# Rewrite of the output tail: residual add, final RMS norm and stores, with scratch moved to the load pool and one more warm-up matmul

A Trainium2 kernel in Tile, reviewed for correctness before it was run.

## The reference

~~~python
import jax, jax.numpy as jnp
from jax import lax
import numpy as np
D_MODEL = 1024
BATCH = 1
SEQ = 256
DEPTH = 1
HEAD_DIM = 64
CONV_WIDTH = D_MODEL // 4
RET_WIDTH = D_MODEL // 4
ATT_WIDTH = D_MODEL // 2
MIX_WIDTH = CONV_WIDTH + RET_WIDTH + ATT_WIDTH
RET_HEADS = RET_WIDTH // HEAD_DIM
ATT_HEADS = ATT_WIDTH // HEAD_DIM
CONV_K = 31
RET_CHUNK = 128
MOBA_BLOCK = 256
MOBA_TOPK = 3
Q_CHUNK = 32
RMS_EPS = 1e-6
LN_EPS = 1e-5
NEG = -1e30
IN_SIZES = (CONV_WIDTH, CONV_WIDTH, CONV_WIDTH,
            RET_WIDTH, RET_WIDTH, RET_WIDTH, RET_WIDTH,
            ATT_WIDTH, ATT_WIDTH, ATT_WIDTH, ATT_WIDTH)
IN_WIDTH = sum(IN_SIZES)
SPLIT_POINTS = tuple(int(s) for s in np.cumsum(IN_SIZES)[:-1])
kernel_name = "hymba_conv_retention_moba_hybrid"
def rmsnorm(x, g):
    xf = x.astype(jnp.float32)
    y = xf * lax.rsqrt(jnp.mean(xf * xf, axis=-1, keepdims=True) + RMS_EPS)
    return (y * g.astype(jnp.float32)).astype(x.dtype)
def split_heads(t, n_heads):
    b, s, _ = t.shape
    return t.reshape(b, s, n_heads, -1).transpose(0, 2, 1, 3)
def merge_heads(t):
    b, n, s, d = t.shape
    return t.transpose(0, 2, 1, 3).reshape(b, s, n * d)
def conformer_conv(val, glu_gate, conv_w, conv_b, ln_g, ln_b, pw_w, pw_b):
    u = val * jax.nn.sigmoid(glu_gate)
    y = lax.conv_general_dilated(u, conv_w[:, None, :], window_strides=(1,),
                                 padding=[(CONV_K - 1, 0)],
                                 dimension_numbers=('NWC', 'WIO', 'NWC'),
                                 feature_group_count=CONV_WIDTH) + conv_b
    yf = y.astype(jnp.float32)
    mu = jnp.mean(yf, axis=-1, keepdims=True)
    var = jnp.mean(jnp.square(yf - mu), axis=-1, keepdims=True)
    yn = ((yf - mu) * lax.rsqrt(var + LN_EPS) * ln_g + ln_b).astype(val.dtype)
    return jax.nn.silu(yn) @ pw_w + pw_b
def retention(q, k, v):
    out_dtype = q.dtype
    q, k, v = (t.astype(jnp.float32) for t in (q, k, v))
    b, h, s, d = q.shape
    c = RET_CHUNK
    n = s // c
    k = k * (d ** -0.5)
    log_g = jnp.log(1.0 - jnp.exp2(-5.0 - jnp.arange(h, dtype=jnp.float32)))
    i = jnp.arange(c, dtype=jnp.float32)
    diff = i[:, None] - i[None, :]
    dec = jnp.where(diff >= 0, jnp.exp(log_g[:, None, None] * jnp.maximum(diff, 0.0)), 0.0)
    qc = q.reshape(b, h, n, c, d)
    kc = k.reshape(b, h, n, c, d)
    vc = v.reshape(b, h, n, c, d)
    scores = jnp.einsum('bhnid,bhnjd->bhnij', qc, kc) * dec[None, :, None]
    intra = jnp.einsum('bhnij,bhnje->bhnie', scores, vc)
    zeta = jnp.exp(log_g[:, None] * (c - 1 - i))
    kv = jnp.einsum('bhnjd,bhnje->nbhde', kc * zeta[None, :, None, :, None], vc)
    g_chunk = jnp.exp(log_g * c)[None, :, None, None]
    def step(state, kv_n):
        return kv_n + g_chunk * state, state
    _, r_prev = lax.scan(step, jnp.zeros((b, h, d, d), jnp.float32), kv)
    xi = jnp.exp(log_g[:, None] * (i + 1.0))
    cross = jnp.einsum('bhnid,nbhde->bhnie', qc, r_prev) * xi[None, :, None, :, None]
    o = (intra + cross).reshape(b, h, s, d)
    mu = jnp.mean(o, axis=-1, keepdims=True)
    var = jnp.mean(jnp.square(o - mu), axis=-1, keepdims=True)
    return ((o - mu) * lax.rsqrt(var + LN_EPS)).astype(out_dtype)
def moba_attention(q, k, v):
    out_dtype = q.dtype
    q, k, v = (t.astype(jnp.float32) for t in (q, k, v))
    b, h, s, d = q.shape
    blk = MOBA_BLOCK
    nblk = -(-s // blk)
    sp = nblk * blk
    kpad = jnp.pad(k, ((0, 0), (0, 0), (0, sp - s), (0, 0)))
    vpad = jnp.pad(v, ((0, 0), (0, 0), (0, sp - s), (0, 0)))
    kb = kpad.reshape(b, h, nblk, blk, d)
    vb = vpad.reshape(b, h, nblk, blk, d)
    scale = d ** -0.5
    slopes = jnp.exp2(-8.0 * (jnp.arange(h, dtype=jnp.float32) + 1.0) / h)
    k_mean = jnp.mean(kb, axis=3)
    gate = jnp.einsum('bhsd,bhnd->bhsn', q, k_mean)
    q_blk = jnp.arange(s) // blk
    past = jnp.arange(nblk)[None, :] < q_blk[:, None]
    gate = jnp.where(past[None, None], gate, NEG)
    topk = min(MOBA_TOPK, nblk)
    _, sel = lax.top_k(gate, topk)
    bi = jnp.arange(b)[:, None, None, None]
    hi = jnp.arange(h)[None, :, None, None]
    n_chunks = s // Q_CHUNK
    def body(ci):
        t0 = ci * Q_CHUNK
        qc = lax.dynamic_slice_in_dim(q, t0, Q_CHUNK, axis=2)
        ic = lax.dynamic_slice_in_dim(sel, t0, Q_CHUNK, axis=2)
        t = (t0 + jnp.arange(Q_CHUNK)).astype(jnp.float32)
        j = t0 // blk
        k_sel = kb[bi, hi, ic]
        v_sel = vb[bi, hi, ic]
        s_sel = jnp.einsum('bhcd,bhckld->bhckl', qc, k_sel) * scale
        pos_sel = (ic[..., None] * blk + jnp.arange(blk)).astype(jnp.float32)
        bias_sel = -slopes[None, :, None, None, None] * (t[None, None, :, None, None] - pos_sel)
        valid = (ic < j)[..., None]
        l_sel = jnp.where(valid, s_sel + bias_sel, NEG).reshape(b, h, Q_CHUNK, topk * blk)
        k_own = lax.dynamic_slice_in_dim(kpad, j * blk, blk, axis=2)
        v_own = lax.dynamic_slice_in_dim(vpad, j * blk, blk, axis=2)
        s_own = jnp.einsum('bhcd,bhld->bhcl', qc, k_own) * scale
        pos_own = (j * blk + jnp.arange(blk)).astype(jnp.float32)
        dist = t[:, None] - pos_own[None, :]
        l_own = jnp.where((dist >= 0)[None, None],
                          s_own - slopes[None, :, None, None] * dist[None, None], NEG)
        p = jax.nn.softmax(jnp.concatenate([l_sel, l_own], axis=-1), axis=-1)
        p_sel = p[..., :topk * blk].reshape(b, h, Q_CHUNK, topk, blk)
        p_own = p[..., topk * blk:]
        return (jnp.einsum('bhckl,bhckld->bhcd', p_sel, v_sel)
                + jnp.einsum('bhcl,bhld->bhcd', p_own, v_own))
    out = lax.map(body, jnp.arange(n_chunks))
    out = out.transpose(1, 2, 0, 3, 4).reshape(b, h, s, d)
    return out.astype(out_dtype)
def setup_inputs(seed: int = 0) -> dict:
    key = jax.random.key(seed)
    ks = jax.random.split(key, 12)
    f32 = jnp.float32
    x = jax.random.normal(ks[0], (BATCH, SEQ, D_MODEL), f32)
    norm_g = 1.0 + 0.05 * jax.random.normal(ks[1], (DEPTH, D_MODEL), f32)
    w_in = jax.random.normal(ks[2], (DEPTH, D_MODEL, IN_WIDTH), f32) * D_MODEL ** -0.5
    conv_w = jax.random.normal(ks[3], (DEPTH, CONV_K, CONV_WIDTH), f32) * CONV_K ** -0.5
    conv_b = 0.02 * jax.random.normal(ks[4], (DEPTH, CONV_WIDTH), f32)
    conv_ln_g = 1.0 + 0.05 * jax.random.normal(ks[5], (DEPTH, CONV_WIDTH), f32)
    conv_ln_b = 0.02 * jax.random.normal(ks[6], (DEPTH, CONV_WIDTH), f32)
    conv_pw_w = jax.random.normal(ks[7], (DEPTH, CONV_WIDTH, CONV_WIDTH), f32) * CONV_WIDTH ** -0.5
    conv_pw_b = 0.02 * jax.random.normal(ks[8], (DEPTH, CONV_WIDTH), f32)
    w_out = jax.random.normal(ks[9], (DEPTH, MIX_WIDTH, D_MODEL), f32) * MIX_WIDTH ** -0.5
    final_g = 1.0 + 0.05 * jax.random.normal(ks[10], (D_MODEL,), f32)
    return {"x": x, "norm_g": norm_g, "w_in": w_in, "conv_w": conv_w, "conv_b": conv_b,
            "conv_ln_g": conv_ln_g, "conv_ln_b": conv_ln_b, "conv_pw_w": conv_pw_w,
            "conv_pw_b": conv_pw_b, "w_out": w_out, "final_g": final_g}
def reference(x, norm_g, w_in, conv_w, conv_b, conv_ln_g, conv_ln_b, conv_pw_w, conv_pw_b,
              w_out, final_g):
    for layer in range(DEPTH):
        hn = rmsnorm(x, norm_g[layer])
        proj = hn @ w_in[layer]
        (a_val, a_glu, a_gate, r_q, r_k, r_v, r_gate,
         m_q, m_k, m_v, m_gate) = jnp.split(proj, SPLIT_POINTS, axis=-1)
        y_a = conformer_conv(a_val, a_glu, conv_w[layer], conv_b[layer], conv_ln_g[layer],
                             conv_ln_b[layer], conv_pw_w[layer], conv_pw_b[layer])
        y_a = y_a * jax.nn.silu(a_gate)
        y_r = merge_heads(retention(split_heads(r_q, RET_HEADS), split_heads(r_k, RET_HEADS),
                                    split_heads(r_v, RET_HEADS)))
        y_r = y_r * jax.nn.silu(r_gate)
        y_m = merge_heads(moba_attention(split_heads(m_q, ATT_HEADS), split_heads(m_k, ATT_HEADS),
                                         split_heads(m_v, ATT_HEADS)))
        y_m = y_m * jax.nn.silu(m_gate)
        y = jnp.concatenate([y_a, y_r, y_m], axis=-1) @ w_out[layer]
        x = x + y
    return rmsnorm(x, final_g)
_drawn_inputs = setup_inputs
def setup_inputs(seed=0):
    import zlib
    import numpy as np
    out = dict(_drawn_inputs(seed))
    spreads = {}
    factors = {'conv_b': 8.0, 'conv_ln_g': 5.448, 'conv_ln_b': 8.0, 'conv_pw_b': 8.0}
    for name, (base, spread) in spreads.items():
        noise = np.random.default_rng([zlib.crc32(name.encode()), seed]).standard_normal(out[name].shape)
        drawn = base * np.exp(spread * noise) if base else spread * noise
        out[name] = __import__('jax').numpy.asarray(drawn.astype(out[name].dtype))
    for name, factor in factors.items():
        out[name] = (out[name] * factor).astype(out[name].dtype)
    return out
~~~

## The kernel before

This version passed the check below.

~~~python
from contextlib import ExitStack
import numpy as np
import concourse.bass as bass
import concourse.tile as tile
from concourse import mybir
from concourse.masks import make_identity
from concourse._compat import with_exitstack
F32 = mybir.dt.float32
BF16 = mybir.dt.bfloat16
F32R = mybir.dt.float32r
AF = mybir.ActivationFunctionType
ALU = mybir.AluOpType
PSUM = bass.MemoryType.PSUM
P = 128
SEQ = 256
D = 1024
KC = D // P
HD = 64
TAPS = 31
RET_HEADS = 4
ATT_HEADS = 8
GW = 512
WARM = 8
RAW, PARTS = 7, 8
SPLIT_AHEAD, LOAD_AHEAD = 4, 6
ON_DVE = set(range(11))
A_VAL, A_GLU, A_GATE, R_Q, R_K, R_V, R_GATE, M_Q, M_K, M_V, M_GATE = (
    0, 256, 512, 768, 1024, 1280, 1536, 1792, 2304, 2816, 3328)
FIRST = [(A_VAL, P), (A_GLU, P), (A_VAL + P, P), (A_GLU + P, P), (R_V, 256), (R_GATE, 256)]
STEPS = ["rq0", "rk0", "rq1", "rk1", "ag0", "ag1"] + [f"mv{i}" for i in range(4)] + \
    [f"mg{i}" for i in range(4)] + ["mq0", "pw"] + [f"{a}{i}" for i in range(4) for a in ("mq", "mk")][1:]
SLOT = {"rq": R_Q, "rk": R_K, "ag": A_GATE, "mg": M_GATE, "mq": M_Q, "mk": M_K}
ROW = {"mv": M_V}
CH = 32
FILL = {"rq0": 4, "rk0": 5, "rq1": 4, "rk1": 4, "ag0": 4, "ag1": 5, "mv0": 5, "mv1": 5, "mv2": 5, "mv3": 5, "mg0": 5,
        "mg1": 5, "mg2": 6}
@with_exitstack
def hybrid(ctx: ExitStack, tc: tile.TileContext, xt, xn, wi, wo, taps, pw, fg, dec, bias, out):
    nc = tc.nc
    const = ctx.enter_context(tc.tile_pool(name="const", bufs=1))
    rawp = ctx.enter_context(tc.tile_pool(name="rawp", bufs=RAW))
    hlp = ctx.enter_context(tc.tile_pool(name="hlp", bufs=PARTS))
    work = ctx.enter_context(tc.tile_pool(name="work", bufs=2))
    psum = ctx.enter_context(tc.tile_pool(name="psum", bufs=6, space=PSUM))
    accp = ctx.enter_context(tc.tile_pool(name="accp", bufs=2, space=PSUM))
    ctx.enter_context(tc.manual_schedule())
    def bank(name):
        return psum.tile([P, 512], F32, name=name, tag="ps")
    def side(name):
        return accp.tile([P, 512], F32, name=name, tag="acc")
    w_of = lambda n: nc.const_aps.tensor(1.0, [P, n], BF16)
    p_warm = side("p_warm")
    for _ in range(WARM):
        nc.tensor.matmul(p_warm, w_of(P), w_of(512), start=True, stop=True)
    tiny = const.tile([P, 2], F32, name="tiny")
    nc.gpsimd.memset(tiny, 0.0)
    nc.scalar.activation(tiny[:, 1:2], tiny[:, 0:1], AF.Sigmoid)
    mhalf = const.tile([P, 8], F32, name="mhalf")
    nc.gpsimd.memset(mhalf, -0.5)
    ident = const.tile([P, P], F32, name="ident")
    make_identity(nc, ident)
    u = const.tile([P, 2, TAPS - 1 + SEQ], F32, name="u")
    nc.gpsimd.memset(u[:, :, :TAPS - 1], 0.0)
    units = []
    for k in range(KC):
        for i in range(2 if k < 2 else 1):
            n = GW if k < 2 else 2 * GW
            units.append((wi, k * 2 * GW + i * GW, n, f"g{k}_{i}"))
    ROWS = len(units)
    at_step, off = {}, KC * 2 * GW
    for name in STEPS:
        at_step[name] = len(units)
        if name == "pw":
            units.append((pw, 0, 512, name))
        else:
            units.append((wi, off, 2 * GW, name))
            off += 2 * GW
    WO = len(units)
    units += [(wo, h * KC * GW + 2 * i * GW, 2 * GW, f"o{h}_{i}") for i in range(4) for h in range(2)]
    raws, parts = {}, {}
    def load(j):
        src, off, n, name = units[j]
        raws[j] = rawp.tile([P, 1024], F32, name="raw_" + name, tag="raw")[:, :n]
        nc.sync.dma_start(out=raws[j], in_=src[:, off:off + n])
    def high(j):
        n, name = units[j][2:]
        hi = hlp.tile([P, 1024], F32R, name="hi_" + name, tag="hi")[:, :n]
        lo = hlp.tile([P, 1024], F32R, name="lo_" + name, tag="lo")[:, :n]
        nc.scalar.copy(out=hi, in_=raws[j])
        parts[j] = hi, lo
    def low(j):
        hi, lo = parts[j]
        eng = nc.vector if j in ON_DVE else nc.gpsimd
        eng.tensor_tensor(out=lo, in0=raws.pop(j), in1=hi.bitcast(F32), op=ALU.subtract)
    at = {"load": 0, "split": 0}
    def ahead(j):
        while at["load"] < min(len(units), j + LOAD_AHEAD + 1) or at["split"] < min(len(units), j + SPLIT_AHEAD + 1):
            if at["split"] < min(at["load"], j + SPLIT_AHEAD + 1) and at["load"] - at["split"] >= RAW - 1 or \
                    at["load"] >= min(len(units), j + LOAD_AHEAD + 1):
                high(at["split"])
                low(at["split"])
                at["split"] += 1
            else:
                load(at["load"])
                extra.get(at["load"], lambda: None)()
                at["load"] += 1
    xt_sb = const.tile([P, CH + KC * SEQ], F32, name="xt_sb", tag="xt_dec")
    xh = const.tile([P, KC, SEQ], F32R, name="xh")
    xl = const.tile([P, KC, SEQ], F32R, name="xl")
    xn_sb = const.tile([P, 2, D], F32, name="xn_sb")
    ch = const.tile([P, CH], F32, name="ch")
    cb = [ch[:, 8 + c:9 + c] for c in range(2)]
    lng = [ch[:, 10 + c:11 + c] for c in range(2)]
    lnb = [ch[:, 12 + c:13 + c] for c in range(2)]
    pwb = [ch[:, 14 + c:15 + c] for c in range(2)]
    tp = const.tile([P, 2, TAPS], F32, name="tp")
    dec_sb = const.tile([P, RET_HEADS, 384], F32, name="dec_sb", tag="xt_dec")
    bias_sb = {0: const.tile([P, 4, 384], F32, name="bias0")}
    fg_sb = const.tile([P, D], F32, name="fg_sb")
    def load_x(k):
        a, b = (0 if k == 0 else CH + k * SEQ), CH + (k + 1) * SEQ
        nc.sync.dma_start(out=xt_sb[:, a:b], in_=xt[:, a:b])
    def load_fg():
        nc.sync.dma_start(out=fg_sb, in_=bass.AP(tensor=fg.tensor, offset=fg.offset, ap=[[0, P], [1, D]]))
    def load_bias(i):
        if i:
            bias_sb[i] = const.tile([P, 4, 384], F32, name="bias1", tag="xt_dec")
        nc.sync.dma_start(out=bias_sb[i], in_=bias[:, 4 * i:4 * i + 4])
    extra = {ROWS + 1: lambda: nc.sync.dma_start(out=tp, in_=taps),
             ROWS + 3: lambda: nc.sync.dma_start(out=dec_sb, in_=dec),
             ROWS + 9: lambda: load_bias(0),
             ROWS + 13: lambda: load_bias(1),
             WO + 7: load_fg}
    def x_chunk(k):
        src, g = xt_sb[:, CH + k * SEQ:CH + (k + 1) * SEQ], xt_sb[:, k:k + 1]
        if k == 0:
            nc.vector.tensor_scalar(xh[:, k], src, g, None, op0=ALU.mult)
        else:
            nc.scalar.activation(xh[:, k], src, AF.Copy, scale=g)
        nc.vector.scalar_tensor_tensor(xl[:, k], src, g, xh[:, k].bitcast(F32), op0=ALU.mult, op1=ALU.subtract)
    def rsqrt(dst, src, n, mul, add):
        t = work.tile([P, 8], F32, name="rs_t", tag="rs_t")[:, :n]
        nc.vector.tensor_scalar(t, src, mul, add, op0=ALU.mult, op1=ALU.add)
        nc.gpsimd.tensor_tensor(out=dst, in0=t, in1=mhalf[:, :n], op=ALU.pow)
    ss = const.tile([P, 2], F32, name="ss")
    rstd = const.tile([P, 2], F32, name="rstd")
    rb_sb = const.tile([P, SEQ], F32, name="rb_sb")
    def square(b):
        junk = work.tile([P, D], BF16, name="junk", tag="junk", bufs=1)
        nc.scalar.activation(junk, xn_sb[:, b], AF.Square, accum_out=ss[:, b:b + 1])
    def mm3(p, lh, ll, rh, rl, first, last):
        nc.tensor.matmul(p, lh, rh, start=first, stop=False)
        nc.tensor.matmul(p, ll, rh, start=False, stop=False)
        return nc.tensor.matmul(p, lh, rl, start=False, stop=last)
    pa = [bank(f"p_a{i}")[:, :SEQ] for i in range(4)]
    pv = [bank("p_rv0"), side("p_rv1")]
    def first_block(k, pieces):
        for w, part in ((0, 0), (0, 1), (1, 0)):
            for i, hi, lo in pieces:
                wt, xs = lo if w else hi, xl if part else xh
                flags = dict(start=(k == 0 and w == 0 and part == 0), stop=(k == KC - 1 and w == 1))
                if i == 0:
                    for c in range(4):
                        nc.tensor.matmul(pa[c], wt[:, c * P:(c + 1) * P], xs[:, k], **flags)
                else:
                    for b in range(2):
                        nc.tensor.matmul(pv[b], xs[:, k, b * P:(b + 1) * P], wt, **flags)
    j = 0
    load_x(0)
    for k in range(KC):
        mine = [j, j + 1] if k < 2 else [j]
        for m in mine:
            load(m)
        if k < KC - 1:
            load_x(k + 1)
        if k in (3, 5):
            nc.sync.dma_start(out=xn_sb[:, k // 4], in_=xn[:, k // 4])
        high(mine[0])
        x_chunk(k)
        low(mine[0])
        for m in mine[1:]:
            high(m)
            low(m)
        if k in (5, 6):
            square(k - 5)
        if k == 6:
            rsqrt(rstd, ss, 2, 1.0 / D, 1e-6)
        if k < 2:
            for i, m in enumerate(mine):
                first_block(k, [(i, *parts.pop(m))])
        else:
            hi, lo = parts.pop(j)
            first_block(k, [(i, hi[:, i * GW:(i + 1) * GW], lo[:, i * GW:(i + 1) * GW]) for i in range(2)])
        j += len(mine)
    nc.vector.tensor_copy(out=ch, in_=xt_sb[:, :CH])
    at["load"] = at["split"] = ROWS
    ahead(ROWS - 1)
    rb = side("p_rb")
    for b in range(2):
        nc.tensor.matmul(rb[:, b * P:(b + 1) * P], rstd[:, b:b + 1].to_broadcast([P, P]), ident, start=True, stop=True)
    nc.scalar.copy(out=rb_sb, in_=rb[:, :SEQ])
    mv = const.tile([P, 2, 512], F32, name="mv")
    mgate = const.tile([P, 4, SEQ], F32, name="mgate")
    rv = const.tile([P, 2, 256], F32, name="rv")
    rgate = const.tile([P, 2, 256], F32, name="rgate")
    def slot(name, between):
        hi, lo = parts.pop(at_step[name])
        p = bank("p_" + name)[:, :SEQ]
        for k in range(KC):
            s = slice(k * P, (k + 1) * P)
            nc.tensor.matmul(p, hi[:, s], xh[:, k], start=(k == 0), stop=False)
            nc.tensor.matmul(p, hi[:, s], xl[:, k], start=False, stop=False)
        for f in between:
            f()
        for k in range(KC):
            s = slice(k * P, (k + 1) * P)
            nc.tensor.matmul(p, lo[:, s], xh[:, k], start=False, stop=(k == KC - 1))
        return p
    row_banks = {}
    def row(name, between):
        hi, lo = parts.pop(at_step[name])
        g, i = name[:2], int(name[2])
        if i == 0:
            row_banks[g] = [bank(f"p_{g}{b}") for b in range(2)]
        for w in range(2):
            if w:
                for f in between:
                    f()
            for k in (2 * i, 2 * i + 1):
                s = slice((k % 2) * GW, (k % 2 + 1) * GW)
                for part in range(2 - w):
                    for b in range(2):
                        nc.tensor.matmul(row_banks[g][b], (xl if part else xh)[:, k, b * P:(b + 1) * P],
                                         (lo if w else hi)[:, s], start=(k == 0 and w == 0 and part == 0),
                                         stop=(k == KC - 1 and w == 1))
        return row_banks[g]
    def scaled(dst, p):
        nc.vector.tensor_tensor(out=dst, in0=p, in1=rb_sb, op=ALU.mult)
    yh = const.tile([P, KC, SEQ], F32R, name="yh")
    yl = const.tile([P, KC, SEQ], F32R, name="yl")
    def put_y(c, src):
        nc.scalar.copy(out=yh[:, c], in_=src)
        nc.vector.tensor_tensor(out=yl[:, c], in0=src, in1=yh[:, c].bitcast(F32), op=ALU.subtract)
    agate = const.tile([P, 2, SEQ], F32, name="agate")
    sh = const.tile([P, 2, SEQ], F32R, name="sh")
    sll = const.tile([P, 2, SEQ], F32R, name="sll")
    acc = [const.tile([P, SEQ], F32, name=f"acc{c}") for c in range(2)]
    sums = [side(f"sums{c}")[:, :SEQ] for c in range(2)]
    todo = [(c, t) for t in range(TAPS) for c in range(2)]
    def glu(c, val, gl):
        sg = work.tile([P, SEQ], F32, name="sg", tag="sg", bufs=1)
        scaled(sg, gl)
        nc.scalar.activation(sg, sg, AF.Sigmoid)
        scaled(val, val)
        nc.vector.tensor_tensor(out=u[:, c, TAPS - 1:], in0=val, in1=sg, op=ALU.mult)
    def fill(n):
        for c, t in todo[:n]:
            w = tp[:, c, t:t + 1]
            if t == 0:
                nc.vector.tensor_scalar(sums[c], u[:, c, :SEQ], w, cb[c], op0=ALU.mult, op1=ALU.add)
            else:
                to = acc if t == TAPS - 1 else sums
                nc.vector.scalar_tensor_tensor(to[c], u[:, c, t:t + SEQ], w, sums[c],
                                               op0=ALU.mult, op1=ALU.add)
        del todo[:n]
    yn = const.tile([P, 2, 256], F32, name="yn")
    def conv_norm():
        for b in range(2):
            p = bank(f"p_ln{b}")
            for c in range(2):
                nc.tensor.transpose(p[:, c * P:(c + 1) * P], acc[c][:, b * P:(b + 1) * P], ident)
            s6 = work.tile([P, 6], F32, name="ln_s", tag="ln_s")
            mvv = work.tile([P, 2], F32, name="ln_mv", tag="ln_mv")
            rs = work.tile([P, 1], F32, name="ln_r", tag="ln_r")
            nc.vector.bn_stats(out=s6, in_=p[:, :256])
            nc.vector.bn_aggr(out=mvv, in_=s6)
            rsqrt(rs, mvv[:, 1:2], 1, 1.0, 1e-5)
            norms.append((b, p, mvv, rs))
    norms = []
    def conv_scale():
        for b, p, mvv, rs in norms:
            nc.vector.tensor_scalar(yn[:, b], p[:, :256], mvv[:, 0:1], rs, op0=ALU.subtract, op1=ALU.mult)
    def conv_back():
        for c in range(2):
            p = bank(f"p_z{c}")[:, :SEQ]
            for b in range(2):
                nc.tensor.transpose(p[:, b * P:(b + 1) * P], yn[:, b, c * P:(c + 1) * P], ident)
            nc.scalar.activation(sh[:, c], p, AF.Silu, bias=lnb[c], scale=lng[c])
            nc.scalar.activation(p, p, AF.Silu, bias=lnb[c], scale=lng[c])
            nc.vector.tensor_tensor(out=sll[:, c], in0=p, in1=sh[:, c].bitcast(F32), op=ALU.subtract)
    def conv_point():
        pwh, pwl = parts.pop(at_step["pw"])
        for c in range(2):
            p = bank(f"p_pw{c}")[:, :SEQ]
            for k in range(2):
                s = slice(k * 256 + c * P, k * 256 + (c + 1) * P)
                mm3(p, pwh[:, s], pwl[:, s], sh[:, k], sll[:, k], k == 0, k == 1)
            nc.vector.scalar_tensor_tensor(p, p, pwb[c], agate[:, c], op0=ALU.add, op1=ALU.mult)
            put_y(c, p)
    rq, rk, st = {}, {}, {}
    def heads(p, name):
        t = work.tile([P, SEQ], F32, name=name, tag=name)
        scaled(t, p)
        return t
    def ret_scores(c):
        ps = [bank(f"p_st{2 * c + a}") for a in range(2)]
        for lhs, rhs, o, n in ((slice(0, P), slice(0, SEQ), 0, 256), (slice(P, SEQ), slice(P, SEQ), 256, P)):
            for a in range(2):
                r = slice(HD * a, HD * (a + 1))
                nc.tensor.matmul(ps[a][:, o:o + n], rk[c][r, lhs], rq[c][r, rhs], start=True, stop=True)
        for a in range(2):
            h = 2 * c + a
            st[h] = work.tile([P, 384], F32, name=f"st{h}", tag="st", bufs=4)
            nc.vector.tensor_tensor(out=st[h], in0=ps[a][:, :384], in1=dec_sb[:, h], op=ALU.mult)
    yr = const.tile([P, 2, 256], F32, name="yr")
    rets = []
    def ret_values():
        for b in range(2):
            p = bank(f"p_ro{b}")
            for h in range(RET_HEADS):
                hs = slice(h * HD, (h + 1) * HD)
                nc.tensor.matmul(p[:, hs], st[h][:, b * P:(b + 1) * P], rv[:, 0, hs], start=True, stop=(b == 0))
                if b:
                    nc.tensor.matmul(p[:, hs], st[h][:, SEQ:], rv[:, 1, hs], start=False, stop=True)
            mv_ = work.tile([P, RET_HEADS, 2], F32, name="gn_mv", tag="gn_mv")
            s6 = {}
            for h in range(RET_HEADS):
                hs = slice(h * HD, (h + 1) * HD)
                s6[h] = work.tile([P, 6], F32, name="gn_s", tag="gn_s", bufs=4)
                nc.vector.bn_stats(out=s6[h], in_=p[:, hs])
            for h in range(RET_HEADS):
                nc.vector.bn_aggr(out=mv_[:, h], in_=s6[h])
            rs = work.tile([P, RET_HEADS], F32, name="gn_r", tag="gn_r")
            rsqrt(rs, mv_[:, :, 1], RET_HEADS, 1.0, 1e-5)
            g3 = rgate[:, b].rearrange("p (h d) -> p h d", d=HD)
            nc.gpsimd.tensor_tensor(out=g3, in0=g3, in1=rs[:, :, None].to_broadcast([P, RET_HEADS, HD]), op=ALU.mult)
            p3 = p[:, :256].rearrange("p (h d) -> p h d", d=HD)
            nc.vector.tensor_tensor(out=p3, in0=p3, in1=mv_[:, :, 0:1].to_broadcast([P, RET_HEADS, HD]),
                                    op=ALU.subtract)
            rets.append(p)
    def ret_back():
        for b, p in enumerate(rets):
            nc.vector.tensor_tensor(out=yr[:, b], in0=p[:, :256], in1=rgate[:, b], op=ALU.mult)
        for c in range(2):
            p = bank(f"p_yr{c}")[:, :SEQ]
            for b in range(2):
                nc.tensor.transpose(p[:, b * P:(b + 1) * P], yr[:, b, c * P:(c + 1) * P], ident)
            put_y(2 + c, p)
    mq, mk, pt, pr = {}, {}, {}, {}
    def scores(hp):
        ps = [bank(f"p_sc{hp}{a}") for a in range(2)]
        for lhs, n, o in ((slice(P, 256), 256, 0), (slice(0, P), P, 256)):
            for a in range(2):
                r = slice(HD * a, HD * (a + 1))
                nc.tensor.matmul(ps[a][:, o:o + n], mq[hp][r, lhs], mk[hp][r, :n], start=True, stop=True)
        soft = []
        for a in range(2):
            h = 2 * hp + a
            pr[h] = work.tile([P, 384], F32, name="pr", tag="st", bufs=4)
            mn = work.tile([P, 2], F32, name="mn", tag="mn", bufs=4)
            sm = work.tile([P, 2], F32, name="sm", tag="sm", bufs=4)
            halves = ((1, slice(0, 256)), (0, slice(256, 384)))
            for b, s in halves:
                nc.vector.tensor_tensor_reduce(ps[a][:, s], ps[a][:, s], bias_sb[h // 4][:, h % 4, s], -0.125, 3.0e38,
                                               ALU.add, ALU.min, mn[:, b:b + 1])
                nc.scalar.activation(ps[a][:, s], ps[a][:, s], AF.Exp, bias=mn[:, b:b + 1], scale=-1.0,
                                     accum_out=sm[:, b:b + 1])
            soft.append((pr[h], ps[a], sm, halves))
        for p, e, sm, halves in soft:
            ri = work.tile([P, 2], F32, name="ri", tag="ri", bufs=4)
            nc.vector.reciprocal(ri, sm)
            for b, s in halves:
                nc.vector.tensor_scalar(p[:, s], e[:, s], ri[:, b:b + 1], None, op0=ALU.mult)
    def turn(hp):
        for a in range(2):
            h = 2 * hp + a
            p = bank(f"p_pt{h}")
            for o, s in ((0, 256), (P, 0), (256, P)):
                nc.tensor.transpose(p[:, o:o + P], pr[h][:, s:s + P], ident)
            pt[h] = work.tile([P, 384], F32, name="pt", tag="pt", bufs=3)
            (nc.scalar.copy if a else nc.vector.tensor_copy)(out=pt[h], in_=p[:, :384])
    def values(hp):
        p = bank(f"p_o{hp}")[:, :SEQ]
        for part in range(2):
            for a in range(2):
                h = 2 * hp + a
                hs, r = slice(h * HD, (h + 1) * HD), slice(HD * a, HD * (a + 1))
                if part == 0:
                    nc.tensor.matmul(p[r], mv[:, 0, hs], pt[h][:, :256], start=True, stop=False)
                else:
                    nc.tensor.matmul(p[r, P:], mv[:, 1, hs], pt[h][:, 256:], start=False, stop=True)
        nc.vector.tensor_tensor(out=p, in0=p, in1=mgate[:, hp], op=ALU.mult)
        put_y(4 + hp, p)
    first, mid, then = {}, {}, {}
    def plan(table, name, f, *args):
        table.setdefault(name, []).append(lambda: f(*args))
    def after(name, n):
        order = [s for s in STEPS if s != "pw"] + [f"o{k}" for k in range(4)]
        return order[order.index(name) + n]
    for c in range(2):
        plan(mid, after("rk1", 1), ret_scores, c)
    plan(mid, "mv0", ret_values)
    plan(then, "mv2", ret_back)
    plan(then, "mg3", conv_norm)
    plan(then, "mq0", conv_scale)
    plan(mid, "mk0", conv_back)
    plan(mid, "mk0", lambda: nc.scalar.activation(tiny[:, 1:2], tiny[:, 0:1], AF.Exp))
    plan(mid, "mk1", conv_point)
    for hp in range(4):
        k = f"mk{hp}"
        if hp > 1:
            plan(mid, after(k, 1), values, hp - 2)
        plan(mid, after(k, 1), scores, hp)
        plan(mid, after(k, 3), turn, hp)
    plan(mid, "o2", values, 2)
    plan(mid, "o3", values, 3)
    glu(0, pa[0], pa[1])
    glu(1, pa[2], pa[3])
    for b in range(2):
        nc.scalar.activation(rgate[:, b], pv[b][:, 256:], AF.Silu, scale=rstd[:, b:b + 1])
        nc.scalar.activation(rv[:, b], pv[b][:, :256], AF.Copy, scale=rstd[:, b:b + 1])
    for name in STEPS:
        g, i = name[:2], name[-1]
        ahead(at_step[name])
        for f in first.get(name, ()):
            f()
        between = mid.get(name, ())
        if g == "pw":
            for f in between:
                f()
        elif g in ROW:
            ps = row(name, between)
            if i == "3":
                for b in range(2):
                    nc.scalar.activation(mv[:, b], ps[b], AF.Copy, scale=rstd[:, b:b + 1])
        else:
            p = slot(name, between)
            if g in ("ag", "mg"):
                t = (agate if g == "ag" else mgate)[:, int(i)]
                scaled(t, p)
                nc.scalar.activation(t, t, AF.Silu)
            else:
                {"rq": rq, "rk": rk, "mq": mq, "mk": mk}[g][int(i)] = heads(p, g)
        for f in then.get(name, ()):
            f()
        fill(FILL.get(name, 0))
    ss2 = const.tile([P, 2, 3], F32, name="ss2")
    ps = {}
    def out_part(half, b, c0, k):
        p = ps[half, b, c0]
        n = p.shape[1]
        hi, lo = parts[WO + 2 * (k // 2) + half]
        c0 += (k % 2) * GW
        s = slice(b * P, (b + 1) * P)
        mm3(p, yh[:, k, s], yl[:, k, s], hi[:, c0:c0 + n], lo[:, c0:c0 + n], k == 0, k == KC - 1)
    keys = [(half, b, c0, n) for b in range(2) for half in range(2)
            for c0, n in (((0, 256), (256, 256)) if half and b else ((0, 512),))]
    for half, b, c0, n in keys:
        ps[half, b, c0] = (side if half and b else bank)(f"p_out{half}{b}{c0}")[:, :n]
    for k in range(4):
        ahead(WO + 2 * k)
        for half, b, c0, _ in keys[:2]:
            out_part(half, b, c0, k)
        for f in mid.get(f"o{k}", ()):
            f()
        for half, b, c0, _ in keys[2:]:
            out_part(half, b, c0, k)
        for f in then.get(f"o{k}", ()):
            f()
    for b in range(2):
        rs = slice(b * P, (b + 1) * P)
        pieces = [key for key in ps if key[1] == b]
        t = work.tile([P, 2], F32, name="fin_t", tag="fin_t")
        r = work.tile([P, 1], F32, name="fin_r", tag="fin_r")
        yg = work.tile([P, 768], F32, name="yg", tag="yg", bufs=1)
        early = 768 if b else GW
        if b == 0:
            for k in range(4, 7):
                for half, _, c0 in pieces:
                    out_part(half, b, c0, k)
        for i, (half, _, c0) in enumerate(pieces):
            for k in range(4 if b else 7, 8):
                out_part(half, b, c0, k)
            p = ps[half, b, c0]
            n = p.shape[1]
            cs = slice(half * GW + c0, half * GW + c0 + n)
            y = xn_sb[:, b, cs]
            now, old = t[:, i % 2:i % 2 + 1], t[:, 1 - i % 2:2 - i % 2]
            nc.vector.tensor_tensor(out=y, in0=p, in1=y, op=ALU.add)
            if cs.stop <= early:
                nc.gpsimd.tensor_tensor(out=yg[:, cs], in0=y, in1=fg_sb[:, cs], op=ALU.mult)
            if i != 2:
                junk = work.tile([P, D], BF16, name="junk", tag="junk", bufs=1)
                nc.scalar.activation(junk[:, :n], y, AF.Square, accum_out=ss2[:, b, i:i + 1])
            if i == 0:
                nc.vector.tensor_scalar(now, ss2[:, b, 0:1], 1.0 / D, 1e-6, op0=ALU.mult, op1=ALU.add)
            elif i == 1:
                nc.vector.scalar_tensor_tensor(now, ss2[:, b, i:i + 1], 1.0 / D, old, op0=ALU.mult, op1=ALU.add)
            else:
                sq = work.tile([P, 256], F32, name="sq", tag="sq", bufs=1)
                nc.vector.tensor_tensor_reduce(sq, y, y, 1.0 / D, old, ALU.mult, ALU.add, now)
        nc.gpsimd.tensor_tensor(out=r, in0=now, in1=mhalf[:, :1], op=ALU.pow)
        o = xn_sb[:, b]
        nc.vector.scalar_tensor_tensor(o[:, early:], o[:, early:], r, fg_sb[:, early:], op0=ALU.mult, op1=ALU.mult)
        nc.sync.dma_start(out=out[rs, early:], in_=o[:, early:])
        cs = slice(0, 256 if b else GW)
        nc.scalar.activation(o[:, cs], yg[:, cs], AF.Copy, scale=r)
        nc.scalar.dma_start(out=out[rs, cs], in_=o[:, cs])
        if b:
            nc.vector.tensor_scalar(o[:, 256:early], yg[:, 256:early], r, None, op0=ALU.mult)
            nc.sync.dma_start(out=out[rs, 256:early], in_=o[:, 256:early])
def _constants():
    h = np.arange(RET_HEADS, dtype=np.float64)
    log_g = np.log1p(-np.exp2(-5.0 - h))
    j = np.arange(P)[:, None]
    i = np.arange(SEQ)[None, :]
    diff = np.concatenate([i - j, (i - j)[:, :P]], axis=1).astype(np.float64)
    dec = np.where(diff >= 0, np.exp(log_g[:, None, None] * np.maximum(diff, 0.0)), 0.0) * HD ** -0.5
    p = np.arange(P)[:, None]
    d = np.concatenate([P + p - np.arange(SEQ)[None, :], p - np.arange(P)[None, :]], axis=1).astype(np.float64)
    slopes = 8.0 * 2.0 ** (-8.0 * (np.arange(ATT_HEADS) + 1.0) / ATT_HEADS)
    bias = -slopes[:, None] * np.where(d >= 0, d, 1e35)[:, None, :]
    return (np.ascontiguousarray(dec.transpose(1, 0, 2).astype(np.float32)), bias.astype(np.float32))
def kernel(x, norm_g, w_in, conv_w, conv_b, conv_ln_g, conv_ln_b, conv_pw_w, conv_pw_b, w_out, final_g):
    import concourse.bacc as _bacc
    from concourse.bass_utils import run_bass_kernel_spmd as _run
    f = lambda a: np.ascontiguousarray(np.asarray(a))
    x2 = f(x)[0]
    w3 = f(w_in)[0].reshape(KC, P, -1).transpose(1, 0, 2)
    groups = [FIRST]
    for name in STEPS:
        if name[:2] in SLOT:
            groups.append([(SLOT[name[:2]] + int(name[2]) * P, P)])
        elif name[-1] == "0" and name[:2] in ROW:
            groups.append([(ROW[name[:2]], GW)])
    wi = np.concatenate(
        [np.concatenate([w3[:, :, a:a + n] for a, n in g], axis=2).reshape(P, -1) for g in groups], axis=1)
    wo3 = f(w_out)[0].reshape(KC, P, D).transpose(1, 0, 2)
    wo = np.concatenate([wo3[:, :, h * GW:(h + 1) * GW].reshape(P, -1) for h in range(2)], axis=1)
    by_part = lambda a: f(a)[0].reshape(-1, P).T
    chan = np.concatenate([by_part(norm_g), by_part(conv_b), by_part(conv_ln_g), by_part(conv_ln_b),
                           by_part(conv_pw_b), np.zeros((P, 16), np.float32)], axis=1)
    dec, bias = _constants()
    arrays = {
        "xt": np.concatenate([chan, x2.reshape(SEQ, KC, P).transpose(2, 1, 0).reshape(P, -1)], axis=1),
        "xn": x2.reshape(2, P, D).transpose(1, 0, 2),
        "wi": wi,
        "wo": wo,
        "taps": f(conv_w)[0].reshape(TAPS, 2, P).transpose(2, 1, 0),
        "pw": f(conv_pw_w)[0].reshape(2, P, 256).transpose(1, 0, 2).reshape(P, -1),
        "fg": f(final_g),
        "dec": dec,
        "bias": bias,
    }
    arrays = {"in_" + k: np.ascontiguousarray(v) for k, v in arrays.items()}
    nc = _bacc.Bacc("TRN2", target_bir_lowering=False, num_devices=1)
    args = [nc.dram_tensor(k, v.shape, mybir.dt.from_np(v.dtype), kind="ExternalInput").ap()
            for k, v in arrays.items()]
    args.append(nc.dram_tensor("out_0", (SEQ, D), F32, kind="ExternalOutput").ap())
    with tile.TileContext(nc, schedule_with_timeline_sim=True) as tc:
        hybrid(tc, *args)
    r = _run(nc, [arrays], core_ids=[0])
    return r.results[0]["out_0"].reshape(1, SEQ, D)
~~~

## The change

The tail is restructured so that each 128-row block follows one plain sequence: finish its output banks, add the residual, take partial sums of squares, form the reciprocal root, scale and store. The scratch for the row times `final_g` moves into the raw load pool, which is idle by then, and covers all of block 0 and the first half of block 1. The three partial means become three columns of one small tile instead of two alternating ones. The last column split gets the name `LAST`, and the warm-up gains one matmul.

~~~diff
--- before.py
+++ after.py
@@ -19,9 +19,9 @@
 TAPS = 31
 RET_HEADS = 4
 ATT_HEADS = 8
 GW = 512
-WARM = 8
+WARM = 9
 RAW, PARTS = 7, 8
 SPLIT_AHEAD, LOAD_AHEAD = 4, 6
 ON_DVE = set(range(11))
 A_VAL, A_GLU, A_GATE, R_Q, R_K, R_V, R_GATE, M_Q, M_K, M_V, M_GATE = (
@@ -31,8 +31,9 @@
     [f"mg{i}" for i in range(4)] + ["mq0", "pw"] + [f"{a}{i}" for i in range(4) for a in ("mq", "mk")][1:]
 SLOT = {"rq": R_Q, "rk": R_K, "ag": A_GATE, "mg": M_GATE, "mq": M_Q, "mk": M_K}
 ROW = {"mv": M_V}
 CH = 32
+LAST = 256
 FILL = {"rq0": 4, "rk0": 5, "rq1": 4, "rk1": 4, "ag0": 4, "ag1": 5, "mv0": 5, "mv1": 5, "mv2": 5, "mv3": 5, "mg0": 5,
         "mg1": 5, "mg2": 6}
 @with_exitstack
 def hybrid(ctx: ExitStack, tc: tile.TileContext, xt, xn, wi, wo, taps, pw, fg, dec, bias, out):
@@ -443,9 +444,9 @@
                 {"rq": rq, "rk": rk, "mq": mq, "mk": mk}[g][int(i)] = heads(p, g)
         for f in then.get(name, ()):
             f()
         fill(FILL.get(name, 0))
-    ss2 = const.tile([P, 2, 3], F32, name="ss2")
+    ss2 = const.tile([P, 2, 2], F32, name="ss2")
     ps = {}
     def out_part(half, b, c0, k):
         p = ps[half, b, c0]
         n = p.shape[1]
@@ -453,9 +454,9 @@
         c0 += (k % 2) * GW
         s = slice(b * P, (b + 1) * P)
         mm3(p, yh[:, k, s], yl[:, k, s], hi[:, c0:c0 + n], lo[:, c0:c0 + n], k == 0, k == KC - 1)
     keys = [(half, b, c0, n) for b in range(2) for half in range(2)
-            for c0, n in (((0, 256), (256, 256)) if half and b else ((0, 512),))]
+            for c0, n in (((0, LAST), (LAST, GW - LAST)) if half and b else ((0, GW),))]
     for half, b, c0, n in keys:
         ps[half, b, c0] = (side if half and b else bank)(f"p_out{half}{b}{c0}")[:, :n]
     for k in range(4):
         ahead(WO + 2 * k)
@@ -468,48 +469,39 @@
         for f in then.get(f"o{k}", ()):
             f()
     for b in range(2):
         rs = slice(b * P, (b + 1) * P)
-        pieces = [key for key in ps if key[1] == b]
-        t = work.tile([P, 2], F32, name="fin_t", tag="fin_t")
+        y = xn_sb[:, b]
+        yg = rawp.tile([P, D], F32, name="yg", tag="raw")
+        junk = work.tile([P, D], BF16, name="junk", tag="junk", bufs=1)
+        t = work.tile([P, 3], F32, name="fin_t", tag="fin_t")
         r = work.tile([P, 1], F32, name="fin_r", tag="fin_r")
-        yg = work.tile([P, 768], F32, name="yg", tag="yg", bufs=1)
-        early = 768 if b else GW
-        if b == 0:
-            for k in range(4, 7):
-                for half, _, c0 in pieces:
-                    out_part(half, b, c0, k)
-        for i, (half, _, c0) in enumerate(pieces):
-            for k in range(4 if b else 7, 8):
+        for i, (half, _, c0) in enumerate(key for key in ps if key[1] == b):
+            for k in range(4, 8):
                 out_part(half, b, c0, k)
             p = ps[half, b, c0]
-            n = p.shape[1]
-            cs = slice(half * GW + c0, half * GW + c0 + n)
-            y = xn_sb[:, b, cs]
-            now, old = t[:, i % 2:i % 2 + 1], t[:, 1 - i % 2:2 - i % 2]
-            nc.vector.tensor_tensor(out=y, in0=p, in1=y, op=ALU.add)
-            if cs.stop <= early:
-                nc.gpsimd.tensor_tensor(out=yg[:, cs], in0=y, in1=fg_sb[:, cs], op=ALU.mult)
-            if i != 2:
-                junk = work.tile([P, D], BF16, name="junk", tag="junk", bufs=1)
-                nc.scalar.activation(junk[:, :n], y, AF.Square, accum_out=ss2[:, b, i:i + 1])
-            if i == 0:
-                nc.vector.tensor_scalar(now, ss2[:, b, 0:1], 1.0 / D, 1e-6, op0=ALU.mult, op1=ALU.add)
-            elif i == 1:
-                nc.vector.scalar_tensor_tensor(now, ss2[:, b, i:i + 1], 1.0 / D, old, op0=ALU.mult, op1=ALU.add)
-            else:
-                sq = work.tile([P, 256], F32, name="sq", tag="sq", bufs=1)
-                nc.vector.tensor_tensor_reduce(sq, y, y, 1.0 / D, old, ALU.mult, ALU.add, now)
-        nc.gpsimd.tensor_tensor(out=r, in0=now, in1=mhalf[:, :1], op=ALU.pow)
-        o = xn_sb[:, b]
-        nc.vector.scalar_tensor_tensor(o[:, early:], o[:, early:], r, fg_sb[:, early:], op0=ALU.mult, op1=ALU.mult)
-        nc.sync.dma_start(out=out[rs, early:], in_=o[:, early:])
-        cs = slice(0, 256 if b else GW)
-        nc.scalar.activation(o[:, cs], yg[:, cs], AF.Copy, scale=r)
-        nc.scalar.dma_start(out=out[rs, cs], in_=o[:, cs])
+            cs = slice(half * GW + c0, half * GW + c0 + p.shape[1])
+            nc.vector.tensor_tensor(out=y[:, cs], in0=p, in1=y[:, cs], op=ALU.add)
+            if b == 0 or i == 0:
+                nc.gpsimd.tensor_tensor(out=yg[:, cs], in0=y[:, cs], in1=fg_sb[:, cs], op=ALU.mult)
+            if i < 2:
+                nc.scalar.activation(junk[:, cs], y[:, cs], AF.Square, accum_out=ss2[:, b, i:i + 1])
+        for i in range(2):
+            nc.vector.tensor_scalar(t[:, i:i + 1], ss2[:, b, i:i + 1], 1.0 / D, t[:, 0:1] if i else 1e-6,
+                                    op0=ALU.mult, op1=ALU.add)
         if b:
-            nc.vector.tensor_scalar(o[:, 256:early], yg[:, 256:early], r, None, op0=ALU.mult)
-            nc.sync.dma_start(out=out[rs, 256:early], in_=o[:, 256:early])
+            sq = work.tile([P, GW - LAST], F32, name="sq", tag="sq", bufs=1)
+            nc.vector.tensor_tensor_reduce(sq, y[:, cs], y[:, cs], 1.0 / D, t[:, 1:2], ALU.mult, ALU.add, t[:, 2:3])
+        nc.gpsimd.tensor_tensor(out=r, in0=t[:, 1 + b:2 + b], in1=mhalf[:, :1], op=ALU.pow)
+        nc.scalar.activation(y[:, :GW], yg[:, :GW], AF.Copy, scale=r)
+        nc.scalar.dma_start(out=out[rs, :GW], in_=y[:, :GW])
+        if b:
+            for cs in (slice(GW, 768), slice(768, D)):
+                nc.vector.scalar_tensor_tensor(y[:, cs], y[:, cs], r, fg_sb[:, cs], op0=ALU.mult, op1=ALU.mult)
+                nc.sync.dma_start(out=out[rs, cs], in_=y[:, cs])
+        else:
+            nc.scalar.activation(y[:, GW:], yg[:, GW:], AF.Copy, scale=r)
+            nc.sync.dma_start(out=out[rs, GW:], in_=y[:, GW:])
 def _constants():
     h = np.arange(RET_HEADS, dtype=np.float64)
     log_g = np.log1p(-np.exp2(-5.0 - h))
     j = np.arange(P)[:, None]
~~~

## The check

The check is the build for the chip, then a run in the instruction-level simulator with its race detector on. The run must end, and the outputs must be finite and agree with the reference within bounds. The ways it can end:

A. it passes
B. a data race: two accesses to the same memory (SBUF, PSUM or DRAM) that nothing orders, a PSUM bank conflict among them
C. a semaphore race: a wait that different increments can meet, or an increment or clear that is not ordered with a wait and can change what the wait sees
D. deadlock or hang: instructions wait on each other for ever, whether the build finds the cycle, the simulator stops, or the run times out
E. NaN or inf turns up in an output or on the way
F. wrong values: finite, but they differ from the reference by more than the check allows
G. a read of memory that was never written or still holds another tile's data, or an access out of bounds
H. the build refuses the kernel: no space, an operand or instruction that the hardware rules do not allow, or a check of the builder such as low-precision accumulation
I. the chip stops the program with an error

## The review, before the run

**Scratch in the load pool.** This is the main new resource. `yg = rawp.tile([P, D], F32, name="yg", tag="raw")` has the same shape as the raw tiles, so the slots do not grow, and the work pool loses its 3 KiB `yg`.
- The last `ahead(WO + 6)` has targets `min(WO + 8, WO + 13)` for loads and `min(WO + 8, WO + 11)` for splits. All eight output units are therefore loaded, copied and subtracted in the code before `yg` is first written.
- The slot's earlier readers are `nc.scalar.copy` and a GpSimd subtract, both earlier in program order, so the wait for the slot cannot close a cycle.
- Two `yg` tiles against seven slots is ample.

**Coverage of `yg`.** Block 0 writes 0:512 and 512:1024 and reads both. Block 1 writes only i = 0, columns 0:512, and reads only `yg[:, :GW]`. Its unwritten half is never read.

**Accumulation.** The first loop issues k = 0..3 for every key, and the tail now issues `for k in range(4, 8)` per piece. Each bank sees k = 0..7 once, with start at 0 and stop at 7. Block 0 loses its interleaving across halves, which affects only timing. `yh[:, 7]` is written by `values(3)`, planned at `o3`, before the tail. Weights come from `parts[WO + 4..7]`, all already split and never popped.

**PSUM.** Block 0 uses two banks. Block 1 uses one bank plus the two `side` banks. `keys` evaluates to the same list as before. PE writes the next piece while DVE reads the finished one, in a different bank. The bank rule in the Trainium skill's "PSUM — Partial Sum Buffer" page is respected.

**Partial sums.** `ss2` is now `[P, 2, 2]`. Squares run under `if i < 2`, so index 2 never occurs.
- Block 0: t0 = ss0/D + 1e-6 and t1 = ss1/D + t0. `pow` reads `t[:, 1:2]`.
- Block 1: the third piece adds columns 768:1024 through `tensor_tensor_reduce` from t1 into t2. After the piece loop `cs` is `slice(768, 1024)`, which matches `sq` at 256 wide. `pow` reads `t[:, 2:3]`.
- Block 0 leaves t2 unwritten and unread.

**Operand forms.** `tensor_scalar(..., 1.0 / D, t[:, 0:1] if i else 1e-6, ...)` mixes an immediate with a `[P, 1]` pointer. The Trainium skill's "VectorE: DVE Perf Modes" page describes a scalar operand as either form. The passing `tensor_tensor_reduce` already mixed an immediate scale with a pointer start value. This is the only operand pattern new to the kernel, and it deserves the least trust.

**In-place reuse of `y`.** ACT overwrites `y[:, :GW]` from `yg`. The earlier readers are the GpSimd product and the Square. The Copy depends on `yg` and on `r`, and `r` depends on the Squares through `t`. Block 1's columns 512:1024 are scaled in place by DVE, also after `r`. Each store reads the range just written, and Tile tracks all of these dependencies.

**`junk`.** There is now one tile per block with bufs=1, written only by ACT in disjoint slices and never read. Block 1's tile follows block 0's on the same engine.

**Engine order.** ACT waits on DVE adds and on `r`. DVE waits on PE and the Squares. Pool's `pow` waits on DVE. PE waits on none of the tail's DVE, ACT or Pool work. There is no cycle.

**Stores.** Block 0 covers 0:512 and 512:1024. Block 1 covers 0:512, 512:768 and 768:1024. Every output column is written once.

**Numerics.** The mean, epsilon and `final_g` product are the same as before. Block 0's second half and block 1's columns 256:512 and 512:768 only change the engine or the order of the products.

**Warm-up.** Nine start/stop matmuls go to the same bank, which is never read before reuse.

Chances: A 92%, B 1.5%, C 0.5%, D 1.5%, E 0.5%, F 1%, G 1%, H 1.5%, I 0.5%.

Forecast: A

## The result

The version passed the check. It also gave the right result on a Trainium2 chip.

## Which parts matter

Each of these was run through the same check:

- the change without its part at lines 23 to 23 (from `WARM = 8`) of the kernel before: passed the check
- the change without its part at lines 472 to 511 (from `pieces = [key for key in ps if key[1] == b]`) of the kernel before: passed the check

## Why

**`yg` in the load pool.** `yg = rawp.tile([P, D], F32, name="yg", tag="raw")` shares seven slots with the raw weight tiles.
- The units count to 10 first blocks, 23 steps and 8 output units, so WO is 33 and there are 41 units.
- At `ahead(WO + 2 * k)` with k = 2 the load target is min(41, 44) and the split target min(41, 42). Every raw tile is therefore loaded, copied by ScalarE and subtracted in code before the tail.
- The first writer of `yg` is the GpSimd product. It stands after the last readers of any raw tile, `high` and `low`, and neither of them needs anything from the tail. The wait for a slot points backwards only, so no cycle forms.

**Which half of `yg` exists.** `if b == 0 or i == 0:` writes all 1024 columns in block 0 and only 0:512 in block 1. Block 1 reads `yg[:, :GW]` and takes columns 512:1024 from `y` and `fg_sb`. Had block 1 also scaled `yg[:, GW:]`, it would have read bytes that its own tile never wrote.

**The mean square.** With `if i < 2:` the squares land in `ss2[:, b, 0]` and `ss2[:, b, 1]`, which fits the new two-column shape. The old tail used `if i != 2:` and never touched the third column either.
- Block 0 ends in t1, which holds both halves plus 1e-6.
- Block 1 covers 0:512 and 512:768 through `ss2`, then adds 768:1024 with `tensor_tensor_reduce` into t2.
- `t[:, 1 + b:2 + b]` picks the right column for each block. A fixed column 1 would have dropped a quarter of block 1's squares, giving finite but wrong output.
- The reduce uses the `cs` left by the piece loop, slice(768, 1024). The later `for cs in (slice(GW, 768), slice(768, D))` rebinds it only afterwards.

**Accumulation groups.** The `o0` to `o3` loop issues k = 0..3 for every key, and `for k in range(4, 8)` issues the rest. Each bank sees one start at k = 0 and one stop at `KC - 1`. Keeping the old bound `4 if b else 7` without the separate k = 4..6 loop would have left k = 4..6, three of the eight contraction chunks, out of each bank of block 0.

**Overwriting `y`.** ScalarE writes `y[:, :GW]` from `yg` and `r`. The GpSimd reader of `y` produced `yg`, and the Squares feed `r` through `ss2` and `t`, so both readers are finished through data dependencies. Between the residual add and the in-place scaling, block 1's columns 512:1024 are read only by the second Square and the reduce, and both lie upstream of `r`.

**Scalar operands.** `t[:, 0:1] if i else 1e-6` puts an immediate and a pointer scalar in one `tensor_scalar`, a form the earlier kernel did not use. The passing build and run accept it.

**What the runs decide.** The full change passed. It also passed without `WARM = 9`, and with the old tail body in place of the new one. The second run shows that the smaller `ss2` and the renamed split also suit the old tail. Neither run tests a wrong variant, so the failures described for slips are read from the code and were not run. No timing is shown, so whether the tail or the ninth warm-up matmul saves anything is not settled.

## On a chip

The version also gave the right result on a Trainium2 chip, so the doubt a simulator pass leaves about values is answered for that run. The `t` chain, where one VectorE instruction writes a `[P, 1]` value that the next reads as a scalar, is close to a pattern the Trainium skill's "VectorE: DVE Perf Modes" page measured as stale without a semaphore, there with `tensor_reduce` as the writer; here the wait is Tile's to insert. Speed and behaviour over many runs rest on nothing shown.

## The review in hindsight

The forecast was right. The steps that decided it were concrete counts. The load and split targets showed every raw tile consumed before `yg` takes a slot, and the per-block list showed that block 1 never reads the unwritten half of `yg`. Tracing `cs` to `slice(768, 1024)` after the loop closed one possible source of wrong values.

The least trusted place, an immediate with a pointer scalar in `tensor_scalar`, was a fair choice, and the build accepted it. The support offered from `tensor_tensor_reduce` was indirect, since that is another instruction.

One thin spot is the `t` chain. The review checked its arithmetic but did not name the same-engine read-after-write from t0 to t1 to t2, leaving it under the general statement that Tile tracks dependencies. It also did not note that the old tail never used `ss2`'s third column; for the new tail the smaller shape rests on `if i < 2`, which the review did name.

## What to carry to other kernels

When scratch moves into a pool that another phase uses, count that phase's tiles and show that their last readers stand before the scratch's first write and need nothing from it. When a tail writes only part of a scratch tile in some trips, list written and read columns per trip. Where partial sums chain through columns of one tile, check that each trip's final read takes the column holding its last piece, and that a loop variable used after its loop still has the value meant.
